# A change to a kernel

A Trainium2 kernel in raw Bass. Each change is traced through the code before it is run; then its result is given, and at the end why.

## The inputs

From the reference program:

~~~python
D_MODEL = 1024
BATCH = 1
SEQ = 512
DEPTH = 1
CHUNK = 64
HEAD_DIM = 64
SB_HEADS = 8
FOX_HEADS = 8
SB_WIDTH = SB_HEADS * HEAD_DIM
FOX_WIDTH = FOX_HEADS * HEAD_DIM
MIX_WIDTH = SB_WIDTH + FOX_WIDTH
FFN_HIDDEN = 2816
Q_BLOCK = 128
N_SUBLAYERS = 3
EPS = 1e-6
IN_COLS = 3 * SB_WIDTH + 4 * FOX_WIDTH + FOX_HEADS
kernel_name = 'hybrid_stickbreak_forgetting_macaron_block'
_drawn_inputs = setup_inputs
def setup_inputs(seed: int = 0) -> dict:
    key = jax.random.key(seed)
    ks = jax.random.split(key, 24)
    f32 = jnp.float32
    def nrm(k, shape, s):
        return jax.random.normal(k, shape, f32) * s
    def gain(k, shape):
        return 1.0 + 0.05 * jax.random.normal(k, shape, f32)
    d = D_MODEL
    return {
        'x': jax.random.normal(ks[0], (BATCH, SEQ, d), f32),
        'c': jax.random.normal(ks[1], (BATCH, d), f32),
        'w_ada': nrm(ks[2], (DEPTH, d, 3 * N_SUBLAYERS * d), 0.5 * d ** -0.5),
        'b_ada': nrm(ks[3], (DEPTH, 3 * N_SUBLAYERS * d), 0.02),
        'g_ffn1': gain(ks[4], (DEPTH, d)),
        'w_ffn1_up': nrm(ks[5], (DEPTH, d, 2 * FFN_HIDDEN), d ** -0.5),
        'w_ffn1_down': nrm(ks[6], (DEPTH, FFN_HIDDEN, d), FFN_HIDDEN ** -0.5),
        'g_mix': gain(ks[7], (DEPTH, d)),
        'w_in': nrm(ks[8], (DEPTH, d, IN_COLS), d ** -0.5),
        'b_forget': 2.0 + 0.5 * jax.random.normal(ks[9], (DEPTH, FOX_HEADS), f32),
        'g_fox_q': gain(ks[10], (DEPTH, HEAD_DIM)),
        'g_fox_k': gain(ks[11], (DEPTH, HEAD_DIM)),
        'g_sb_out': gain(ks[12], (DEPTH, SB_WIDTH)),
        'g_fox_out': gain(ks[13], (DEPTH, FOX_WIDTH)),
        'w_out': nrm(ks[14], (DEPTH, MIX_WIDTH, d), MIX_WIDTH ** -0.5),
        'g_ffn2': gain(ks[15], (DEPTH, d)),
        'w_ffn2_up': nrm(ks[16], (DEPTH, d, 2 * FFN_HIDDEN), d ** -0.5),
        'w_ffn2_down': nrm(ks[17], (DEPTH, FFN_HIDDEN, d), FFN_HIDDEN ** -0.5),
        'g_final': gain(ks[18], (d,)),
    }
def setup_inputs(seed=0):
    import zlib
    import numpy as np
    out = dict(_drawn_inputs(seed))
    spreads = {}
    factors = {'g_ffn1': 7.599,
     'g_mix': 3.992,
     'g_fox_q': 8.0,
     'g_fox_k': 8.0,
     'g_sb_out': 27.889,
     'g_fox_out': 42.478,
     'g_ffn2': 7.903}
    for name, (base, spread) in spreads.items():
        noise = np.random.default_rng([zlib.crc32(name.encode()), seed]).standard_normal(out[name].shape)
        drawn = base * np.exp(spread * noise) if base else spread * noise
        out[name] = __import__('jax').numpy.asarray(drawn.astype(out[name].dtype))
    for name, factor in factors.items():
        out[name] = (out[name] * factor).astype(out[name].dtype)
    return out
~~~

## The kernel

This version passes the check below. Parts that the changes do not touch are left out, as marked.

~~~python
from contextlib import ExitStack
import concourse.bass as bass
from concourse import mybir
ALU = mybir.AluOpType
ACT = mybir.ActivationFunctionType
F32 = mybir.dt.float32
F32R = mybir.dt.float32r
BF16 = mybir.dt.bfloat16
AX_X = mybir.AxisListType.X
EXP_LN_SET = "natural_log_exp_and_others"
P = 128
SEQ = 512
TB = SEQ // P
D = 1024
KC = D // P
FFN = 2816
FC = FFN // P
HD = 64
# ... lines 19 to 23 left out
WS = 1024
K_HALF = FC // 2
K_GROUPS = ((0, 4), (4, 8), (8, K_HALF))
P1, P5, P2, P6, P7, P4, P3 = range(7)
N_DOWN = 7 * 4
# ... lines 29 to 31 left out
LOW_STEPS = ((0, 1), (2,), (), ())
# ... lines 33 to 46 left out
B_LOOP = 2
XR_BANK = (5, 6, 7, 0, 1, 2, 3, 0)
SCALE_A, SCALE_B, SHIFT_A, SHIFT_B = range(4)
ON_PE = (5,)
ADA_SHARES = (4, 4) + (3, 3, 2) * 6
T_UP1 = 0
T_DOWN1 = T_UP1 + 2 * FC
T_MIX = T_DOWN1 + N_DOWN
N_MIX = 4 * 2 + 2 * JOBS + (JOBS - SBJ)
T_OUT = T_MIX + N_MIX
T_UP2 = T_OUT + KC
# ... lines 58 to 64 stand in the diff
    for add, source in enumerate((first, second)) for half in range(2))
RAW = 4
# ... lines 67 to 85 left out
CHUNKS = chunks()
# ... lines 87 to 133 left out
    queue = [(c, part, half) for c, chunk in enumerate(CHUNKS)
             for part in range(2 if chunk[0] == "v" else 1) for half in range(2)]
# ... lines 136 to 142 left out
        c, part, half = queue[0]
# ... lines 144 to 194 left out
        before = units[p - 1] if p else None
# ... lines 196 to 258 left out
):
    ctx = ExitStack()
    with ctx:
        def sem(name):
            return ctx.enter_context(nc.semaphore(name))
# ... lines 264 to 270 left out
        def at(name, shape, dt, offset):
            return nc.alloc_sbuf_tensor_at(name, shape, dt, offset=slab_base + offset)
# ... lines 273 to 279 left out
        w_raw = keep("w_raw", [P, RAW, WS])
# ... lines 281 to 283 left out
        ident = keep("ident", [P, P])
# ... lines 285 to 295 left out
        cond = keep("cond", [P, KC])
# ... lines 297 to 306 left out
        h_offset = top[0]
        h_hi = keep("h_hi", [P, KC, SEQ], F32R)
# ... lines 309 to 315 stand in the diff
        xr = at("xr", [P, KC, SEQ], F32, region + TB * D * 4)
        scale_line = at("scale_line", [P, 2, SEQ], F32, region + 2 * FC * SEQ * 4 + 3 * D * 4)
        vecs = at("vecs", [P, P], F32, region + 109056)
        ada_first = at("ada_first", [P, 4, KC, SEQ], F32, region + 2 * TB * D * 4)
        w2_hi = at("w2_hi", [P, SPLIT, WS], F32R, region)
        w2_lo = at("w2_lo", [P, SPLIT, WS], F32R, region + SPLIT * WS * 4)
        KB = 1024
        combos = [at(f"combo{n}", [P, 2, 4, HALF], F32R, region + 8 * n * KB) for n in range(4)]
        t2, t1, t3, t4 = combos
        hid_offset = region + 68 * KB
        raw_base = [region + 56 * KB, raw_offset, split_offset]
# ... lines 327 to 411 left out
        w_sums = nc.dram_tensor("w_sums", (4 * SEQ, (FC - SEVEN0) * P), F32).ap()
        d_sums = [nc.dram_tensor(f"d_sums{e}", (4, K_HALF * P, SEQ), F32).ap() for e in range(2)]
        bank = [ctx.enter_context(nc.psum_tensor(f"bank{i}", [P, SEQ], F32)) for i in range(8)]
        wf_zero = sem("wf_zero")
        block_in = [[sem(f"block{p}_in{n}") for n in range(KC // 2)] for p in range(4)]
        piece_in, up_in = block_in, block_in[0:3]
        x_in = [sem(f"x_in{tb}") for tb in range(TB)]
        down_in = block_in[3] + [sem("down_in4"), sem("down_in5"), x_in[0]]
# ... lines 420 to 422 left out
        ada_red, amp_done = sem("ada_red"), sem("amp_done")
        rowsel_done, sq_zero = sem("rowsel_done"), sem("sq_zero")
# ... lines 425 to 431 stand in the diff
        vec_turned, vec_cols = sem("vec_turned"), sem("vec_cols")
        cond_ready = sem("cond_ready")
# ... lines 434 to 436 left out
        xn_done, h_hi_done, h_done = sem("xn_done"), sem("h_hi_done"), sem("h_done")
        ada_mul, ada_col, ada_out, coef = sem("ada_mul"), sem("ada_col"), sem("ada_out"), sem("coef")
# ... lines 439 to 466 left out
        sums_made = sem("sums_made")
# ... lines 468 to 478 left out
        out_v = w_out.rearrange("o (k p) n -> (o p) k n", p=P)
        ada_v = w_ada.rearrange("o (k p) n -> (o p) k n", p=P)
        def col(row, n=1):
# ... lines 482 to 486 left out
        def tile8(buf, slot, k=KC):
            return buf[:, slot, 0:WS].rearrange("p (k n) -> p k n", k=KC)[:, 0:k, :]
# ... lines 489 to 522 left out
        def uses(f, q):
            return T_UP2 + 4 * (f - 1) + (2, 1, 3, 4)[q]
        def parts(f, n):
            return 3 * (f - SEVEN0) + n
        def half_of(buf, n, width=HALF):
# ... lines 528 to 548 left out
        def product_bank(e, i, n):
            if (i, n) == (P3, 3):
# ... lines 551 to 554 left out
        def added(e, s):
            return (X_DOWN1, X_DOWN2)[e] + sum(len(parts) for _, parts, _ in SETS[:s]) + (s > 2)
        def last_added(e, n):
            return added(e, len(SETS)) + n
        def chunk_done(e, i, n):
            last = n if (i, n) in ((P3, 2), (P3, 3)) else n | 1
            return t_down[e] + 4 * i + last + 1
# ... lines 562 to 567 stand in the diff
        def turn_place(tb, half):
            return bank[((2, 4), (3, 5), (6, 6), (1, 1))[tb][half]]
# ... lines 570 to 575 left out
        block = ctx.enter_context(nc.Block())
        @block.gpsimd
        def _(pool):
            g = nc.gpsimd
            made = [0]
            def link(ins):
                made[0] += 1
                ins.then_inc(consts, 1)
# ... lines 584 to 601 left out
            def repeat_k(j):
                pool.wait_ge(*k_made(j))
                g.dma_start(k_hh[j % 2][HD:P, 0, :].bitcast(F32), k_hh[j % 2][0:HD, 0, :].bitcast(F32))\
# ... lines 605 to 671 stand in the diff
                pool.wait_ge(k_zero, n + 1)
            pool.wait_ge(h_done, 2 * KC)
            for n, part in enumerate((v_hi[:, :, :, 1, :], v_lo[:, :, :, 1, :], pt_hi[:, :, ZERO_BLOCK, :],
                                      pt_lo[:, :, ZERO_BLOCK, :], f_cum[:])):
                if n == 4:
                    pool.wait_ge(w_used, T_MIX + 2)
                g.memset(part.bitcast(F32), 0.0).then_inc(mix_zero, 1)
                pool.wait_ge(mix_zero, n + 1)
                if n == 0:
                    repeat_k(0)
# ... lines 682 to 691 stand in the diff
            def load_w(t, slot, dst, src):
                sp.wait_ge(w_lo_done, t - RAW + 1)
                sp.dma_start(dst, src).then_inc(w_in_sem[slot], 16)
            def load_up(ffn, base, f, j):
                for half in range(2):
                    load_w(base + 2 * f + half, 2 * j + half, tile8(w_raw, 2 * j + half),
                           up_v[ffn][:, :, bass.ds(f * P + half * FFN, P)])
            def load_up_first(n):
# ... lines 700 to 707 stand in the diff
                  .then_inc(piece_in[p][n], 16)
            def load_piece(p):
                for n in range(KC // 2):
                    load_pair(p, n)
            for tb in range(TB):
                sp.dma_start(x_nat[:, tb, :], x[0, tb * P:(tb + 1) * P, :]).then_inc(x_in[tb], 16)
# ... lines 714 to 723 left out
            sp.dma_start(b_f[:], b_forget.rearrange("o h -> h o")).then_inc(fbias_in, 16)
            sp.dma_start(wf_raw[:], in_v[:, :, 7 * 512:7 * 512 + JOBS]).then_inc(wf_in, 16)
            sp.wait_ge(ada_mul, 2 * KC)
            products = [0]
# ... lines 728 to 736 left out
            def load_down(e, t):
                i, n = divmod(t, 4)
                if e == 0 and t in (0, 2):
                    sp.wait_ge(w_used, 4)
                elif e == 0 and t == 1:
                    sp.wait_ge(w_lo_done, T_DOWN1 - 1)
                elif t >= D_RAW[e]:
                    sp.wait_ge(w_used, t_down[e] + t - D_RAW[e] + 1)
                    if (e, t) == (0, 24):
                        sp.wait_ge(hid_done, 3 * P7 + 3)
                        sp.wait_ge(t_sum, SUMS)
                elif e == 0:
                    sp.wait_ge(w_used, T_DOWN1)
                elif t < 2:
                    sp.wait_ge(w_used, uses(FC - 3, 3))
                elif t < 4:
                    sp.wait_ge(w_used, uses(FC - 1, (0, 2)[t - 2]))
                else:
                    sp.wait_ge(w_used, T_DOWN2)
                    sp.wait_ge(hid_f32, 2 * FC)
                if i in (P1, P2, P4):
                    k_half, c_half = {P1: (0, 0), P2: (1, 0), P4: (1, 1)}[i]
                    k = k_half * K_HALF
                    src = down_v[e][:, k:k + K_HALF, c_half * SEQ + n * P:c_half * SEQ + (n + 1) * P]
# ... lines 761 to 768 stand in the diff
                load_down(0, t)
            def load_mix(t, dst, src):
# ... lines 771 to 776 stand in the diff
                    for part in range(2):
                        t = tile + part
                        load_mix(t, tile4(w_raw, t % RAW), in_v[:, 4 * part:4 * part + 4, c0:c0 + 256])
# ... lines 780 to 788 stand in the diff
            def load_seven(f, q):
                n = f - SEVEN0
                if n == 0:
                    sp.wait_ge(w_used, T_UP2)
                elif n == 1:
                    sp.wait_ge(w_lo_done, T_UP2 + RAW)
                elif n == 2:
                    sp.wait_ge(w_used, T_UP2 + 4)
# ... lines 797 to 803 stand in the diff
                    src = up_v[1][:, 4:KC, FFN + f * P:FFN + (f + 1) * P]
                else:
                    src = sums_v[:, KC * (q - 1):KC * q, n * P:(n + 1) * P]
                sp.dma_start(up_raw[n % 3][q][:].rearrange("p (k n) -> p k n", n=P), src).then_inc(up_in[n % 3][q], 16)
# ... lines 808 to 810 left out
            for t in range(N_DOWN):
                load_down(1, t)
                if t == D_RAW[1]:
                    sp.wait_ge(w_used, T_DOWN2)
                    sp.wait_ge(hid_f32, 2 * FC)
                    sp.dma_start(gfin_row[:], g_final.partition_broadcast(P)).then_inc(gfin_in, 16)
            for tb in range(2):
                sp.wait_ge(y_first, tb + 3)
                sp.wait_ge(y_done, tb + 1)
                sp.dma_start(out[0, tb * P:(tb + 1) * P, :], y[:, tb, :]).then_inc(stored, 16)
            for tb in range(2, TB):
                sp.wait_ge(y_done, tb + 1)
                sp.dma_start(out[0, tb * P:(tb + 1) * P, 0:512], y[:, tb, 0:512]).then_inc(stored, 16)
            sp.wait_ge(stored, 16 * 6)
        @block.tensor
        def _(pe):
# ... lines 827 to 840 left out
            def scale_rest_row():
                pe.wait_ge(scale_rest, KC - ON_PE[SCALE_A])
                mm(bank[4 + SCALE_A][:], ones[:, 0:1].broadcast_to([P, P]), ada_acc[:, SEQ:2 * SEQ],
# ... lines 844 to 850 left out
            def shift_columns(p):
                pe.wait_ge(ada_mul, KC * (p - 1))
                for j in range(4):
# ... lines 854 to 865 stand in the diff
                    mm(bank[b][:].rearrange("p (b n) -> p b n", n=P), ident_bf[:],
                       ident_bf[:].rearrange("p (o n) -> p o n", o=1).broadcast_to([P, 4, P]), start=True, stop=True)
            def turn_x(k):
                if k >= 4:
                    pe.wait_ge(x_upd, k - 3)
                for tb in range(TB):
                    if k == 0:
                        pe.wait_ge(x_in[tb], 16)
                    last = nc.tensor.transpose(bank[k % 4][:, tb * P:(tb + 1) * P],
                                               x_nat[:, tb, k * P:(k + 1) * P], ident[:])
# ... lines 876 to 894 left out
            nc.tensor.transpose(bank[7][:, 0:P], vecs[:], ident[:]).then_inc(vec_turned, 1)
# ... lines 896 to 921 left out
            for k0 in (0, 2):
                for n in range(2):
                    for k in range(k0, k0 + 2):
                        pe.wait_ge(h_done, k + 1)
# ... lines 926 to 935 left out
            for k in range(4, KC):
                pe.wait_ge(h_done, k + 1)
# ... lines 938 to 941 left out
            for n in range(2, 4):
                for k in range(4, KC):
                    last = tile_chunk(T_UP1, n, k, w2_hi, w2_lo)
                last.then_inc(w_used, 1)
            def up_pair(base, f, j, hid0):
                for half in range(2):
# ... lines 948 to 950 left out
                    for k in range(KC):
                        last = three(bank[2 * half + j][:], tile8(w_hi, half)[:, k, :], tile8(w_lo, half)[:, k, :],
                                     h_hi[:, k, :], h_lo[:, k, :], k == 0, k == KC - 1)
                    last.then_inc(w_used, 1)
# ... lines 955 to 963 stand in the diff
                pe.wait_ge(sq_folded, 2 * (s - 1) + h + 1)
                mm(bank[b][:, 0:HALF], ones[:, 0:1].broadcast_to([P, P]), (rstd if s == 1 else ssum)[:, side(h)], start=True, stop=True)\
                    .then_inc((sum_left, sum_done)[h], 1)
            def down_chunk(e, i, n):
                dst = product_bank(e, i, n)
                opens = i in (P1, P5, P6) and n % 2 == 0 or (i, n) == (P3, 3)
                if i in (P2, P7, P4, P3):
                    pe.wait_ge(out_kept, evacuated(e, {P2: 1, P7: 4, P4: 5, P3: 2}[i], (n | 1) + 1))
                elif i == P5 and n == 0:
                    pe.wait_ge(hid_f32, FC * (e + 1))
                elif e == 0 and i == P1:
# ... lines 975 to 980 left out
                for k in range(K_HALF):
                    if n == 0 and k in (0, 4, 8):
                        pe.wait_ge(hid_done, MOVES * e + 3 * i + k // 4 + 1)
                    last = three(dst, d_hi(e, t)[:, k, :], d_lo(e, t)[:, k, :], x_hi[e][i % 2][:, k, :],
                                 x_lo[e][i % 2][:, k, :], opens and k == 0, k == K_HALF - 1, skip=True)
                    if (e, i, n, k) == (1, P3, 3, 5):
# ... lines 987 to 989 left out
                last.then_inc(w_used, 1)
# ... lines 991 to 996 stand in the diff
            pe.wait_ge(wf_split, 1)
# ... lines 998 to 1003 left out
            def first_tiles(i, k, h):
                if k == h == 0:
                    split_ready(T_MIX + i)
# ... lines 1007 to 1020 left out
            for k in range(KC):
                pe.wait_ge(h_done, KC + k + 1)
# ... lines 1023 to 1031 left out
            for step in STEPS:
                kind = step[0]
                if kind == "proj":
# ... lines 1035 to 1047 left out
                    if what == "v":
                        part = t - first_tile
                        for kk in range(2 * half, 2 * half + 2):
                            k = 4 * part + kk
                            for tb in range(TB):
                                dst = bank[tb // 2][:, (tb % 2) * 256:(tb % 2) * 256 + 256]
# ... lines 1054 to 1276 left out
        def _(act):
# ... lines 1278 to 1316 left out
            def moving_high(e, i, j):
                k0, k1 = K_GROUPS[j]
                if i == P1:
                    act.wait_ge(hid_f32, FC * e + k1)
                    act.wait_ge(w_used, uses(FC - 2, 3) if e else 4)
                elif i == P5:
                    act.wait_ge(t_sum, SUMS * e + 1 + j)
                    if e:
                        act.wait_ge(part_done, parts(FC - 1, 3))
                else:
                    if i in t_made:
                        act.wait_ge(t_sum, SUMS * e + t_made[i] + j - 2)
                    act.wait_ge(w_used, t_down[e] + 4 * (i - 1))
                a(x_hi[e][i % 2][:, k0:k1, :], quadrant(e, i)[:, k0:k1, :], ACT.Copy, scale=-1.0 if i == P3 else 1.0)\
                    .then_inc(hid_hi_done, 1)
# ... lines 1332 to 1385 left out
            def keep_fifth(f):
                n = f - SEVEN0
                act.wait_ge(w_used, uses(f, 1))
# ... lines 1389 to 1391 left out
            def silu_left(f):
                act.wait_ge(w_used, uses(f, 0))
# ... lines 1394 to 1398 left out
            def split_first(t, hi):
                act.wait_ge(w_in_sem[t % RAW], landed(t, t % RAW))
                a(hi[:, t % SPLIT, :], w_raw[:, t % RAW, :], ACT.Copy).then_inc(w_hi_done, 1)
# ... lines 1402 to 1406 left out
            def split_up(n):
# ... lines 1408 to 1410 left out
                a((w_hi if n < 2 else w2_hi)[:, n % SPLIT, :], w_raw[:, n, :], ACT.Copy).then_inc(w_hi_done, 1)
# ... lines 1412 to 1414 left out
            def h_first(k):
                act.wait_ge(ada_out, 2 if k < 4 else 4)
# ... lines 1417 to 1419 left out
            def silu_first(f):
                act.wait_ge(w_used, 2 * f + 1)
                act.wait_ge(h_done, KC)
# ... lines 1423 to 1437 left out
            def up_chunk(f):
                for half in range(2):
                    t = 2 * f + half
                    split_hi(t + SPLIT, half, (2 * (f % 2) + half + SPLIT) % RAW)
# ... lines 1442 to 1449 left out
            silu_first(1)
            for f in range(2, FC - 1):
# ... lines 1452 to 1463 stand in the diff
            nc.scalar.preload_act_table_set(EXP_LN_SET)
            down_high(0, 2)
# ... lines 1466 to 1472 left out
                act.wait_ge(sq_folded, 1)
                a(sq_late[:, n, :], xT[:, n, side(1)], ACT.Square).then_inc(sq_done, 1)
# ... lines 1475 to 1481 stand in the diff
                        done = i if n else i - 1
                        for m in range(2):
                            for part, entry in enumerate(SETS):
# ... lines 1485 to 1491 left out
            def mix_first(i):
                act.wait_ge(w_in_sem[(T_MIX + i) % RAW], landed(T_MIX + i, (T_MIX + i) % RAW))
                act.wait_ge(ada_mul, KC * NBLOCK)
                a((w6_hi, w7_hi)[i][:], w_raw[:, (T_MIX + i) % RAW, :], ACT.Copy).then_inc(w_hi_done, 1)
# ... lines 1496 to 1499 left out
            def side_rstd(s, h, b):
                act.wait_ge((sum_left, sum_done)[h], s)
                a(rstd[:, side(h)], bank[b][:, 0:HALF], ACT.Ln, bias=EPS, scale=1.0 / D).then_inc((ln_left, ln_done)[h], 1)
# ... lines 1503 to 1524 left out
            for k in range(KC):
                side_high(1, 1, k)
                if k == 3:
                    t = T_MIX + 2
                    act.wait_ge(w_in_sem[t % RAW], landed(t, t % RAW))
                    act.wait_ge(ada_out, NBLOCK + 2)
                    a(w4_hi[:], w_raw[:, t % RAW, :], ACT.Copy).then_inc(w_hi_done, 1)
# ... lines 1532 to 1535 left out
            for step in STEPS:
# ... lines 1537 to 1556 left out
                elif kind == "evac":
# ... lines 1558 to 1576 left out
                    else:
                        if n >= 2:
                            act.wait_ge(s_done, 5 * (n - 1))
                        for h in range(2):
                            rows = slice(h * HD, (h + 1) * HD)
# ... lines 1582 to 1608 left out
                elif kind == "part":
# ... lines 1610 to 1617 left out
                    else:
                        act.wait_ge(nrm_f32, m + 1)
                        act.wait_ge(s_done, 5 * (n - 1))
                        for h in range(2):
                            rows = slice(h * HD, (h + 1) * HD)
# ... lines 1623 to 1737 left out
            def square_out(tb, half, c0, c1, column):
                src = turn_place(tb, half)[:, c0:c1]
# ... lines 1740 to 1791 left out
        def _(dve):
# ... lines 1793 to 1802 left out
            def moving_sum(e, i, j):
                rows = slice(*K_GROUPS[j])
                (h11, h12), (h21, h22) = ([part[:, rows, :] for part in row] for row in quarter[e])
                if i == P5:
                    dve.wait_ge(hid_f32, FC * e + K_HALF)
                    dve.wait_ge(hid_done, MOVES * e + 1 + j)
                    ins = v.tensor_tensor(h11, h12, h11, ALU.subtract)
                elif i == P6:
                    dve.wait_ge(hid_f32, FC * (e + 1))
                    dve.wait_ge(hid_done, MOVES * e + 6)
                    ins = v.tensor_tensor(h11, h22, h11, ALU.subtract)
                elif i == P4:
                    dve.wait_ge(hid_done, MOVES * e + 9)
                    dve.wait_ge(t_sum, SUMS * e + 4 + j)
                    ins = v.tensor_tensor(h21, h21, h11, ALU.subtract)
                else:
                    dve.wait_ge(t_sum, SUMS * e + 1 + j)
                    ins = v.tensor_tensor(h12, h12, h22, ALU.subtract)
                ins.then_inc(t_sum, 1)
            def moving_low(e, i, j):
                rows = slice(*K_GROUPS[j])
                dve.wait_ge(hid_hi_done, MOVES * e + 3 * i + j + 1)
                lo, full, hi = x_lo[e][i % 2][:, rows, :], quadrant(e, i)[:, rows, :], x_hi[e][i % 2][:, rows, :].bitcast(F32)
                if i == P3:
                    ins = v.scalar_tensor_tensor(lo, full, -1.0, hi, ALU.mult, ALU.subtract)
                else:
                    ins = v.tensor_tensor(lo, full, hi, ALU.subtract)
                ins.then_inc(hid_done, 1)
# ... lines 1831 to 1839 left out
            def last_update(e, n):
                dve.wait_ge(w_used, chunk_done(e, P3, n))
                dve.wait_ge(x_upd, last_added(e, n))
                v.scalar_tensor_tensor(xT[:, n, side(1)], product_bank(e, P3, n), gate_neg[e][:, n:n + 1], xT[:, n, side(1)],
                                       ALU.mult, ALU.add).then_inc(x_upd, 1)
# ... lines 1845 to 1857 left out
            def fold_last(n):
                dve.wait_ge(sq_done, 4 + n)
                dve.wait_ge(sq_added, 6 + n)
                v.tensor_tensor(rstd[:, side(1)], rstd[:, side(1)], sq_late[:, n, :], ALU.add)\
# ... lines 1862 to 1873 stand in the diff
                if k % 2 == 0:
                    dve.wait_ge(piece_in[p][k // 2], 16)
                if k == 0:
                    ins = v.tensor_scalar(ada_acc[:, c0:c0 + SEQ], ada_first[:, p, 0, :], cond[:, 0:1], None, ALU.mult)
                else:
                    dve.wait_ge(ada_mul, KC * (p - 2) + k)
                    ins = v.scalar_tensor_tensor(ada_acc[:, c0:c0 + SEQ], ada_first[:, p, k, :], cond[:, k:k + 1],
                                                 ada_acc[:, c0:c0 + SEQ], ALU.mult, ALU.add)
                ins.then_inc(ada_mul, 1)
            def scale_rest_product(k):
                acc = ada_acc[:, SEQ:2 * SEQ]
                if k == ON_PE[SCALE_A]:
                    dve.wait_ge(piece_in[SCALE_A][k // 2], 16)
                    ins = v.tensor_scalar(acc, ada_first[:, SCALE_A, k, :], cond[:, k:k + 1], None, ALU.mult)
                else:
# ... lines 1889 to 1891 left out
                    ins = v.scalar_tensor_tensor(acc, ada_first[:, SCALE_A, k, :], cond[:, k:k + 1], acc, ALU.mult, ALU.add)
                ins.then_inc(scale_rest, 1)
            def piece_sum(order, c0, b):
                dve.wait_ge(ada_col, order)
                v.tensor_tensor(ada[:, c0:c0 + 4], bank[b][:, 0:4], vcol[:, c0:c0 + 4], ALU.add).then_inc(ada_out, 1)
            def first_amp(half):
                dve.wait_ge(ada_out, half + 2)
# ... lines 1899 to 1907 stand in the diff
                    v.tensor_reduce(small[:, 16 + 4 * half:20 + 4 * half],
                                           bank[4 + half][:].rearrange("p (j n) -> p j n", n=P), AX_X, ALU.add).then_inc(ada_red, 1)
                dve.wait_ge(ada_red, 2 * columns - 8)
                v.tensor_tensor(ada[:, bass.ds(KC * block, KC)], small[:, 16:24], vcol[:, bass.ds(KC * block, KC)], ALU.add)\
                    .then_inc(ada_out, 1)
            def coefficients(s):
                dve.wait_ge(ada_out, 3 * s + 4)
                v.scalar_tensor_tensor(amp[:], ada[:, (3 * s + 1) * KC:(3 * s + 2) * KC], 1.0, col(R_G[s], KC),
                                       ALU.add, ALU.mult).then_inc(coef, 1)
# ... lines 1917 to 1927 left out
            def combo_low(n, dst, src, scale):
                dve.wait_ge(combo_hi, n)
                full, hi = combo_f32[:, src, :, :], dst[:, 0, :, :].bitcast(F32)
                if scale is None:
                    ins = v.tensor_tensor(dst[:, 1, :, :], full, hi, ALU.subtract)
                else:
                    ins = v.scalar_tensor_tensor(dst[:, 1, :, :], full, scale, hi, ALU.mult, ALU.subtract)
                ins.then_inc(combo_done, 1)
# ... lines 1936 to 1951 left out
            def right_gate(f):
                n = f - SEVEN0
                dve.wait_ge(w_used, uses(f, 2))
# ... lines 1955 to 1960 left out
            def left_up(f):
                dve.wait_ge(w_used, uses(f, 3))
# ... lines 1963 to 1983 left out
            def h_low_first(k):
                dve.wait_ge(h_hi_done, k + 1)
                dve.wait_ge(xn_done, k + 1)
                v.tensor_tensor(h_lo[:, k, :], tmp[:, k % 4, :], h_hi[:, k, :].bitcast(F32), ALU.subtract)\
                    .then_inc(h_done, 1)
            def hidden_first(f):
                dve.wait_ge(silu_done, f + 1)
                dve.wait_ge(w_used, 2 * f + 2)
                v.tensor_tensor(hid1[:, f, :], tmp_a[:, f % 2, :], bank[2 + f % 2][:], ALU.mult).then_inc(hid_f32, 1)
            dve.wait_ge(cond_e, 1)
            v.tensor_scalar(cond[:], cond[:], 1.0, None, ALU.add).then_inc(cond_1, 1)
            dve.wait_ge(cond_1, 1)
            v.reciprocal(cond[:], cond[:]).then_inc(cond_r, 1)
            dve.wait_ge(cond_r, 1)
            dve.wait_ge(vec_cols, 1)
            v.tensor_tensor(cond[:], cond[:], col(R_C, KC), ALU.mult).then_inc(cond_ready, 1)
# ... lines 2000 to 2016 left out
            dve.wait_ge(ada_out, 2)
# ... lines 2018 to 2035 left out
            dve.wait_ge(ada_out, 4)
# ... lines 2037 to 2046 left out
            hidden_first(0)
# ... lines 2048 to 2054 stand in the diff
                for half in range(2):
                    one_product()
                    if f < FC - 1:
                        split_lo(T_UP1 + 2 * f + half + SPLIT, half, (2 * (f % 2) + half + SPLIT) % RAW)
                    elif half == 0:
                        down_low(0, 0)
                for _ in range(share - 2):
# ... lines 2062 to 2080 stand in the diff
                dve.wait_ge(hid_f32, FC)
                if s == 2:
# ... lines 2083 to 2092 left out
            wf_k = wf[:, 0:KC * HD].rearrange("p (k n) -> p k n", n=HD)
            v.tensor_copy(wf_k[:, :, 0:JOBS], wf_raw[:]).then_inc(wf_split_hi, 1)
# ... lines 2095 to 2107 stand in the diff
                        for j in SUM_STEPS[i][1][n]:
                            moving_sum(0, SUM_STEPS[i][0], j)
# ... lines 2110 to 2115 stand in the diff
            down_low(0, N_DOWN - 1)
            fold_quarter("x21")
            def low_apart(i, hi, lo):
                dve.wait_ge(w_hi_done, T_MIX + i + 1)
                for c in range(2):
                    last = v.tensor_tensor(lo[c][:], half_of(w_raw[:, (T_MIX + i) % RAW, :], c, WS // 2),
# ... lines 2122 to 2127 left out
            def side_update(s, h):
                dve.wait_ge(*((left_done, s - 1), (w_used, T_UP2))[h])
                n = KC - 1
                v.scalar_tensor_tensor(xT[:, n, side(h)], bank[(1, 3)[h]][:, 0:HALF], gate[:, n:n + 1], xT[:, n, side(h)],
                                       ALU.mult, ALU.add).then_inc((x_left, x_upd)[h], 1)
# ... lines 2133 to 2137 left out
            def side_low(s, h, k):
                dve.wait_ge(*((h_hi_left, KC * (s - 1) + k + 1), (h_hi_done, KC * s + k + 1))[h])
                v.scalar_tensor_tensor(h_lo[:, k, side(h)], h_f32[:, k, side(h)] if s == 2 else tmp[:, k % 4, side(h)],
                                       ada[:, 3 * KC * s + k:3 * KC * s + k + 1], h_hi[:, k, side(h)].bitcast(F32),
                                       ALU.add, ALU.subtract).then_inc((h_left, h_done)[h], 1)
# ... lines 2143 to 2167 left out
            for k in range(1, KC):
                side_normed(1, 1, k)
                side_low(1, 1, k - 1)
                if k == 4:
                    dve.wait_ge(w_hi_done, T_MIX + 3)
# ... lines 2173 to 2177 left out
            for step in STEPS:
# ... lines 2179 to 2206 left out
                elif kind == "evac":
                    ci = step[1]
                    what, n, b, tile = CHUNKS[ci]
                    if what == "v":
                        for half in range(2):
                            n_hi += 1
                            dve.wait_ge(chunk_hi, n_hi)
                            dst = (n % 2, slice(4 * half, 4 * half + 4), slice(0, 3, 2))
# ... lines 2215 to 2223 left out
                    else:
                        n_hi += 1
                        dve.wait_ge(chunk_hi, n_hi)
                        for h in range(2):
                            rows, other = slice(h * HD, (h + 1) * HD), slice((1 - h) * HD, (2 - h) * HD)
# ... lines 2229 to 2236 left out
                elif kind == "scale":
# ... lines 2238 to 2244 left out
                    src = bank[6 if what == "o" else CHUNKS[ci][2]]
# ... lines 2246 to 2252 left out
                elif kind == "part":
# ... lines 2254 to 2259 left out
                    else:
                        dve.wait_ge(nrm_hi, m + 1)
                        for h in range(2):
                            rows, other = slice(h * HD, (h + 1) * HD), slice((1 - h) * HD, (2 - h) * HD)
# ... lines 2264 to 2502 left out
~~~

## The check

Each version is built for the chip and then run in the instruction-level simulator with its race detector on. The run must end, and the outputs must be finite and agree with the reference within bounds. A version can fail by a data race, a semaphore race, a deadlock, NaN or inf, wrong values, a read of memory that it has not written, or a refusal by the build. The simulator fills memory that was never written with NaN and refuses most reads of bytes that still belong to an earlier tile.

## Change 1, to the kernel above

~~~diff
--- before.py
+++ after.py
@@ -58,7 +58,6 @@
 SEVEN0 = 2
 T_DOWN2 = T_UP2 + 2 * SEVEN0 + 4 * (FC - SEVEN0)
 HALF = SEQ // 2
-N_PIECES = 8 * 4
 S2, S1, S3, S4 = range(4)
 DOWN_PIECES = tuple((name, *source, half, add) for name, first, second in (
     (S1, (0, 1), (1, 1)), (S2, (0, 0), (S1, None)), (S3, (0, 0), (0, 1)), (S4, (1, 0), (S2, None)))
@@ -309,7 +308,8 @@
         h_lo = keep("h_lo", [P, KC, SEQ], F32R)
         region = top[0]
         hid1 = at("hid1", [P, FC, SEQ], F32, region + 44 * 1024)
-        ada_w = at("ada_w", [P, 2, D], F32, region + 2 * FC * SEQ * 4)
+        ada_w = [at(f"ada_w{n}", [P, D], F32, region + (88, 92, 22, 26)[n] * 1024)[:] for n in range(4)]
+        ada_other = at("ada_other", [P, D], F32, region + 30 * 1024)
         ada_acc = at("ada_acc", [P, D], F32, region + 2 * FC * SEQ * 4 + 2 * D * 4)
         xr_nat = at("xr_nat", [P, TB, D], F32, region)
         x_nat = at("x_nat", [P, TB, D], F32, region + TB * D * 4)
@@ -425,7 +425,7 @@
         cond_e, cond_1, cond_r = sem("cond_e"), sem("cond_1"), sem("cond_r")
         vec_zero, vec_in, fbias_in, wf_in = sem("vec_zero"), sem("vec_in"), sem("fbias_in"), sem("wf_in")
         w_in_sem = [sem(f"w_loaded{i}") for i in range(RAW)]
-        ada_in = [sem("ada_loaded0"), sem("ada_loaded1")]
+        ada_in = [sem("ada_loaded0"), sem("ada_loaded1"), x_in[1], x_in[2]]
         gfin_in = sem("gfin_in")
         consts = sem("consts")
         w_hi_done, w_lo_done, w_used = sem("w_hi_done"), sem("w_lo_done"), sem("w_used")
@@ -562,6 +562,26 @@
         def down_landed(e, t):
             slot = t % D_RAW[e]
             return 16 * (t // D_RAW[e] + 1) + (0 if slot in (4, 5) else 16) + 64 * e
+        def ada_landed(p):
+            return ada_in[p % 4], 16 * (p // 4 + 1) + (0, 0, 16, 16)[p % 4]
+        def copied(c):
+            return ada_in[c % 3], 16 * (7 * KC // 4 + c // 3 + 1) + (0, 0, 16)[c % 3]
+        def sums_rows(name, r):
+            row = name * SEQ + r * P
+            return w_sums[row:row + P, :]
+        def pieces_rows(src, r):
+            return src[r * P:(r + 1) * P, :]
+        def down_rows(e, k_half, c_half, half):
+            r0 = k_half * K_HALF * P + half * (K_HALF * P // 2)
+            return (w_ffn1_down, w_ffn2_down)[e].rearrange("o k n -> (o k) n")[r0:r0 + K_HALF * P // 2,
+                                                                              c_half * SEQ:(c_half + 1) * SEQ]
+        def down_sum(e, name, half):
+            return d_sums[e][name, half * (K_HALF * P // 2):(half + 1) * (K_HALF * P // 2), :]
+        c0 = SEVEN0 * P
+        width = (FC - SEVEN0) * P
+        w_rows = w_ffn2_up.rearrange("o k n -> (o k) n")
+        gate_a, gate_b = w_rows[0:SEQ, c0:FFN], w_rows[SEQ:D, c0:FFN]
+        up_a, up_b = w_rows[0:SEQ, FFN + c0:2 * FFN], w_rows[SEQ:D, FFN + c0:2 * FFN]
         def x_quarter(where):
             k0, h = x_part[where]
             return xT[:, k0:k0 + 4, side(h)]
@@ -605,67 +625,36 @@
                     .then_inc(k_twice[j % 2], 16)
                 g.dma_start(k_hh[j % 2][0:HD, 1, :].bitcast(F32), k_hh[j % 2][HD:P, 1, :].bitcast(F32))\
                     .then_inc(k_twice[j % 2], 16)
-            c0 = SEVEN0 * P
-            width = (FC - SEVEN0) * P
-            w_rows = w_ffn2_up.rearrange("o k n -> (o k) n")
-            gate_a, gate_b = w_rows[0:SEQ, c0:FFN], w_rows[SEQ:D, c0:FFN]
-            up_a, up_b = w_rows[0:SEQ, FFN + c0:2 * FFN], w_rows[SEQ:D, FFN + c0:2 * FFN]
             pieces = [0]
-            def sums_rows(name, r):
-                row = name * SEQ + r * P
-                return w_sums[row:row + P, :]
-            def pieces_rows(src, r):
-                return src[r * P:(r + 1) * P, :]
-            def one_piece(dst, src, add):
-                n = pieces[0]
-                if n:
-                    pool.wait_ge(sums_made, 16 * n)
-                dst, src = (a.rearrange("p (c n) -> p c n", c=2) for a in (dst, src))
-                if add:
-                    ins = g.dma_start(dst, src, accum_op=ALU.add, max_dma_last_dim=2 * width)
-                else:
-                    ins = g.dma_start(dst, src)
-                ins.then_inc(sums_made, 16)
+            def add_piece(dst, src, last_dim):
+                if pieces[0]:
+                    pool.wait_ge(sums_made, 16 * pieces[0])
+                g.dma_start(dst, src, accum_op=ALU.add, max_dma_last_dim=last_dim).then_inc(sums_made, 16)
                 pieces[0] += 1
             def copied_after(t):
                 pool.wait_ge(w_used, t)
-            upward = ([(S1, up_a, r, False) for r in range(4)] + [(S3, gate_a, r, False) for r in range(4)]
-                      + [(S2, gate_a, r, False) for r in range(4)] + [(S4, gate_b, r, False) for r in range(4)]
-                      + [(S1, up_b, r, True) for r in range(4)] + [(S3, up_a, r, True) for r in range(4)]
-                      + [(S2, S1, r, True) for r in range(4)] + [(S4, S2, r, True) for r in range(4)])
+            upward = ([(S1, up_b, r) for r in range(4)] + [(S3, up_a, r) for r in range(4)]
+                      + [(S2, S1, r) for r in range(4)] + [(S4, S2, r) for r in range(4)])
             begun = [0]
             def up_pieces(count):
-                for name, src, r, add in upward[begun[0]:begun[0] + count]:
-                    one_piece(sums_rows(name, r), sums_rows(src, r) if src in (S1, S2) else pieces_rows(src, r), add)
+                for name, src, r in upward[begun[0]:begun[0] + count]:
+                    pool.wait_ge(*copied({S1: 0, S3: 4, S2: 8, S4: 12}[name] + r))
+                    src = sums_rows(src, r) if src in (S1, S2) else pieces_rows(src, r)
+                    dst, src = (a.rearrange("p (c n) -> p c n", c=2) for a in (sums_rows(name, r), src))
+                    add_piece(dst, src, 2 * width)
                 begun[0] += count
-            down_rows = [w.rearrange("o k n -> (o k) n") for w in (w_ffn1_down, w_ffn2_down)]
             def down_piece(e, name, k_half, c_half, half, add):
-                pool.wait_ge(sums_made, 16 * pieces[0])
-                rows = K_HALF * P // 2
-                dst = d_sums[e][name, half * rows:(half + 1) * rows, :]
-                if c_half is None:
-                    src = d_sums[e][k_half, half * rows:(half + 1) * rows, :]
+                src = down_sum(e, k_half, half) if c_half is None else down_rows(e, k_half, c_half, half)
+                if add:
+                    add_piece(down_sum(e, name, half), src, 2048)
                 else:
-                    r0 = k_half * K_HALF * P + half * rows
-                    src = down_rows[e][r0:r0 + rows, c_half * SEQ:(c_half + 1) * SEQ]
-                if add:
-                    ins = g.dma_start(dst, src, accum_op=ALU.add, max_dma_last_dim=2048)
-                else:
-                    ins = g.dma_start(dst, src)
-                ins.then_inc(sums_made, 16)
-                pieces[0] += 1
-            for n, piece in enumerate(DOWN_PIECES[:12]):
-                copied_after(T_UP1 + 4 + 13 * n // 5)
+                    if pieces[0]:
+                        pool.wait_ge(sums_made, 16 * pieces[0])
+                    g.dma_start(down_sum(e, name, half), src).then_inc(sums_made, 16)
+                    pieces[0] += 1
+            for n, piece in enumerate(DOWN_PIECES):
+                copied_after(T_UP1 + 4 + 3 * n if n < 12 else T_DOWN1 + 1 + 4 * (n - 12))
                 down_piece(0, *piece)
-            for n in range(2):
-                copied_after(T_UP1 + 36 + 3 * n)
-                up_pieces(1)
-            for n, piece in enumerate(DOWN_PIECES[12:]):
-                copied_after(T_DOWN1 + 1 + 3 * n)
-                down_piece(0, *piece)
-            for n in range(4):
-                copied_after(T_DOWN1 + 13 + 3 * n)
-                up_pieces(1)
             pool.wait_ge(w_used, T_MIX)
             for n, part in enumerate((k_l_a[HD:P, 0, :], k_l_a[0:HD, 1, :], k_l_b[HD:P, 0, :], k_l_b[0:HD, 1, :])):
                 g.memset(part.bitcast(F32), 0.0).then_inc(k_zero, 1)
@@ -682,10 +671,11 @@
             up_pieces(2)
             for j in range(1, JOBS):
                 repeat_k(j)
-                up_pieces((3, 4, 3, 2, 5, 2, 5)[j - 1])
-            for n, piece in enumerate(DOWN_PIECES):
-                if n >= 3:
-                    copied_after(T_DOWN2 + 1 + 4 * (n - 14) if n >= 14 else uses(SEVEN0 + 1 + 3 * (n - 3) // 2, 3))
+                up_pieces((3, 3, 2, 1, 3, 1, 1)[j - 1])
+            for n, piece in enumerate([piece for piece in DOWN_PIECES if piece[-1]]):
+                pool.wait_ge(*copied(16 + n))
+                if n >= 2:
+                    copied_after(uses(SEVEN0 + 1 + 3 * (n - 2), 3))
                 down_piece(1, *piece)
         @block.sync
         def _(sp):
@@ -700,8 +690,9 @@
                 c0 = n // 2 * P + n % 2 * FFN
                 sp.dma_start(tile8(w_raw, n), up_v[0][:, :, c0:c0 + P]).then_inc(w_in_sem[n], 16)
             def load_ada(block, k):
-                sp.wait_ge(ada_mul, KC * block + k - 1)
-                sp.dma_start(ada_w[:, k % 2, :], ada_v[:, k, bass.ds(block * D, D)]).then_inc(ada_in[k % 2], 16)
+                p = KC * (block - B_LOOP) + k
+                sp.wait_ge(ada_mul, KC * block + k - 3)
+                sp.dma_start(ada_w[p % 4], ada_v[:, k, block * D:(block + 1) * D]).then_inc(ada_in[p % 4], 16)
             def load_pair(p, n):
                 c0 = (p < 2) * D + p % 2 * SEQ
                 sp.dma_start(ada_first[:, p, 2 * n:2 * n + 2, :], ada_v[:, 2 * n:2 * n + 2, c0:c0 + SEQ])\
@@ -761,8 +752,8 @@
                 else:
                     name = {P5: S1, P6: S2, P7: S3, P3: S4}[i]
                     if n == 0:
-                        sp.wait_ge(sums_made, 16 * ({S1: 4, S2: 8, S3: 12, S4: 18}[name] if e == 0 else
-                                                    N_PIECES + 16 + {S1: 4, S2: 8, S3: 12, S4: 16}[name]))
+                        sp.wait_ge(sums_made, 16 * ({S1: 4, S2: 8, S3: 12, S4: 16}[name] if e == 0 else
+                                                    32 + {S1: 2, S2: 4, S3: 6, S4: 8}[name]))
                     src = d_sums[e][name].rearrange("(k p) n -> p k n", p=P)[:, :, n * P:(n + 1) * P]
                 sp.dma_start(d_raw(e, t), src).then_inc(down_in[t % D_RAW[e]], 16)
             for t in range(N_DOWN):
@@ -771,6 +762,22 @@
                 if t < T_MIX + RAW:
                     sp.wait_ge(w_used, T_DOWN1 + 25 + (t - T_MIX) // 2)
                 load_w(t, t % RAW, dst, src)
+                if T_MIX + 4 <= t < T_MIX + 20:
+                    copy_piece()
+            copies = ([(sums_rows(name, r), pieces_rows(src, r)) for name, src in ((S1, up_a), (S3, gate_a), (S2, gate_a), (S4, gate_b))
+                       for r in range(4)]
+                      + [(down_sum(1, name, half), down_rows(1, k_half, c_half, half))
+                         for name, k_half, c_half, half, add in DOWN_PIECES if not add])
+            copies_begun = [0]
+            def copy_piece():
+                c = copies_begun[0]
+                if c >= 3:
+                    sp.wait_ge(*copied(c - 3))
+                dst, src = copies[c]
+                if c < 16:
+                    dst, src = (a.rearrange("p (c n) -> p c n", c=2) for a in (dst, src))
+                sp.dma_start(dst, src).then_inc(copied(c)[0], 16)
+                copies_begun[0] += 1
             for kind, n, _, tile in CHUNKS:
                 if kind == "v":
                     c0 = (2 if n < 2 else 5) * 512 + (n % 2) * 256
@@ -780,9 +787,10 @@
                 else:
                     c0 = (3 * 512 if n >= SBJ else 0) + (n % SBJ) * P + {"q": 0, "k": 512, "g": 3 * 512}[kind]
                     load_mix(tile, tile8(w_raw, tile % RAW), in_v[:, :, c0:c0 + P])
-            with sp.Fori(0, KC // RAW) as i:
-                for j in range(RAW):
-                    load_w(T_OUT + RAW * i + j, j, tile8(w_raw, j), out_v[:, :, bass.ds((RAW * i + j) * P, P)])
+            for t in range(T_OUT, T_OUT + KC):
+                n = t - T_OUT
+                load_w(t, t % RAW, tile8(w_raw, t % RAW), out_v[:, :, n * P:(n + 1) * P])
+                copy_piece()
             for f in range(SEVEN0):
                 load_up(1, T_UP2, f, f)
             sums_v = w_sums.rearrange("(k p) n -> p k n", p=P)
@@ -797,7 +805,7 @@
                 else:
                     sp.wait_ge(w_used, uses(f - 3, q))
                 if n == 0 and q == 1:
-                    sp.wait_ge(sums_made, 16 * (N_PIECES + 16))
+                    sp.wait_ge(sums_made, 16 * 32)
                 if q == 0:
                     src = up_v[1][:, :, f * P:(f + 1) * P]
                 elif q == 3:
@@ -854,12 +862,12 @@
                     last = mm(bank[4 + p - (p % 2) * 2][:, j:j + 1], ada_acc[:, p % 2 * SEQ + j * P:p % 2 * SEQ + (j + 1) * P],
                               ones[:], start=True, stop=True)
                 last.then_inc(ada_col, 1)
-            def ada_turn(products, read):
-                pe.wait_ge(ada_mul, products)
-                pe.wait_ge(ada_out, read)
+            def ada_turn(m):
+                pe.wait_ge(ada_mul, (m + 3) * KC)
+                pe.wait_ge(ada_out, m + 4)
                 for j in range(KC):
                     last = nc.tensor.transpose(bank[4 + j // 4][:, j % 4 * P:(j % 4 + 1) * P],
-                                               ada_acc[:, j * P:(j + 1) * P], ident[:])
+                                               (ada_acc, ada_other)[m % 2][:, j * P:(j + 1) * P], ident[:])
                 last.then_inc(ada_col, 1)
             def warm(n, b=6):
                 for _ in range(n):
@@ -955,9 +963,9 @@
             turned_blocks = [0]
             for f in range(2, FC):
                 up_pair(T_UP1, f, f % 2, 0)
-                if sum(ADA_SHARES[:f - 1]) % KC == 0:
+                if f > 2 and sum(ADA_SHARES[:f - 2]) % KC == 0:
                     m = turned_blocks[0]
-                    ada_turn((m + 3) * KC, m + 4)
+                    ada_turn(m)
                     turned_blocks[0] += 1
             side_bank = (bank[1][:, 0:HALF], bank[3][:, 0:HALF])
             def side_sum(s, h, b):
@@ -991,6 +999,8 @@
             for i in (P1, P5, P2, P6, P7, P4, P3):
                 for n in range(4):
                     down_chunk(0, i, n)
+                    if (i, n) == (P1, 1):
+                        ada_turn(6)
                     if (i, n) == (P3, 1):
                         side_sum(1, 0, 2)
             pe.wait_ge(ada_out, NBLOCK + 2)
@@ -1452,12 +1462,8 @@
                 up_chunk(f)
                 if 16 <= f < 19:
                     moving_high(0, P1, f - 16)
-                elif f == FC - 2:
-                    moving_high(0, P5, 0)
-                    moving_high(0, P5, 1)
             f = FC - 1
             down_high(0, 0)
-            moving_high(0, P5, 2)
             act.wait_ge(w_used, 2 * f + 1)
             a(tmp_a[:, f % 2, :], bank[f % 2][:], ACT.Silu).then_inc(silu_done, 1)
             down_high(0, 1)
@@ -1475,7 +1481,7 @@
             act.wait_ge(gacc_done, 2)
             for i in (P1, P5, P2, P6, P7, P4, P3):
                 for n in range(4):
-                    if P1 < i < P3:
+                    if i < P3:
                         for j in HIGH_STEPS[n]:
                             moving_high(0, i + 1, j)
                     if n % 2 == 0 and (i or n):
@@ -1862,12 +1868,13 @@
                     .then_inc(sq_folded if n == 3 else sq_added, 1)
             v.memset(vecs[:], 0.0).then_inc(vec_zero, 1)
             v.memset(wf[:].bitcast(F32), 0.0).then_inc(wf_zero, 1)
-            def ada_product(k, source, products):
+            def ada_product(p):
+                k, acc = p % KC, (ada_acc, ada_other)[p // KC % 2]
                 if k == 0:
-                    ins = v.tensor_scalar(ada_acc[:], source, cond[:, 0:1], None, ALU.mult)
+                    ins = v.tensor_scalar(acc[:], ada_w[p % 4], cond[:, 0:1], None, ALU.mult)
                 else:
-                    dve.wait_ge(ada_mul, products)
-                    ins = v.scalar_tensor_tensor(ada_acc[:], source, cond[:, k:k + 1], ada_acc[:], ALU.mult, ALU.add)
+                    dve.wait_ge(ada_mul, KC * B_LOOP + p)
+                    ins = v.scalar_tensor_tensor(acc[:], ada_w[p % 4], cond[:, k:k + 1], acc[:], ALU.mult, ALU.add)
                 ins.then_inc(ada_mul, 1)
             def piece_product(p, k):
                 c0 = p % 2 * SEQ
@@ -1899,9 +1906,6 @@
                 v.scalar_tensor_tensor(amp[:, 4 * half:4 * half + 4], ada[:, KC + 4 * half:KC + 4 * half + 4], 1.0,
                                        vcol[:, R_G[0] + 4 * half:R_G[0] + 4 * half + 4], ALU.add, ALU.mult)\
                     .then_inc(amp_done, 1)
-            def block_product(block, k):
-                dve.wait_ge(ada_in[k % 2], 64 * block + 16 * (k // 2) - 112)
-                ada_product(k, ada_w[:, k % 2, :], KC * block + k)
             def ada_sum(block, columns):
                 dve.wait_ge(ada_col, columns)
                 for half in range(2):
@@ -2048,7 +2052,8 @@
             hidden_first(1)
             products, blocks_made = [0], [0]
             def one_product():
-                block_product(B_LOOP + products[0] // KC, products[0] % KC)
+                dve.wait_ge(*ada_landed(products[0]))
+                ada_product(products[0])
                 products[0] += 1
             for f in range(2, FC):
                 share = ADA_SHARES[f - 2]
@@ -2062,19 +2067,16 @@
                     one_product()
                 if 17 <= f < 20:
                     moving_low(0, P1, f - 17)
-                elif f == FC - 2:
-                    for j in range(3):
-                        moving_sum(0, P5, j)
                 elif f == FC - 1:
                     g0 = 2 * KC
                     dve.wait_ge(ada_out, 5)
                     v.tensor_scalar(gate[:], ada[:, g0:g0 + KC], 0.5, None, ALU.mult).then_inc(gacc_done, 1)
                     v.tensor_scalar(gate_neg[0], ada[:, g0:g0 + KC], -0.5, None, ALU.mult).then_inc(gacc_done, 1)
-                    moving_low(0, P5, 0)
-                    moving_low(0, P5, 1)
+                    for j in range(3):
+                        moving_sum(0, P5, j)
                     down_low(0, 1)
                 hidden_first(f)
-                if products[0] % KC == 0:
+                if f > 2 and sum(ADA_SHARES[:f - 2]) % KC == 0:
                     ada_sum(B_LOOP + blocks_made[0], 5 + blocks_made[0])
                     blocks_made[0] += 1
             def start_squares(s):
@@ -2095,13 +2097,11 @@
             dve.wait_ge(wf_split_hi, 1)
             v.tensor_tensor(wf_k[:, :, 32:32 + JOBS], wf_raw[:], wf_k[:, :, 0:JOBS].bitcast(F32), ALU.subtract)\
                 .then_inc(wf_split, 1)
-            moving_low(0, P5, 2)
             down_low(0, 2)
             for i in (P1, P5, P2, P6, P7, P4):
                 for n in range(4):
-                    if i > P1:
-                        for j in LOW_STEPS[n]:
-                            moving_low(0, i + 1, j)
+                    for j in LOW_STEPS[n]:
+                        moving_low(0, i + 1, j)
                     if 4 * i + n + LEAD < N_DOWN:
                         down_low(0, 4 * i + n + LEAD)
                     if i in SUM_STEPS:
@@ -2110,6 +2110,8 @@
                     if i in ADD_STEPS:
                         for part in ADD_STEPS[i][n]:
                             add_out(0, part, int(i == P2 and part == 1))
+                    if (i, n) == (P1, 2):
+                        ada_sum(B_LOOP + 6, 11)
                     if n == 3 and (i, 2) in SQUARED:
                         fold_quarter(SQUARED[i, 2])
             add_out(0, 6, 0)
~~~

### Trace

1. Hunks in order.
- `N_PIECES` goes.
- `ada_w` becomes four 4 KiB slots at region+88, 92, 22 and 26 KiB. `ada_other` is new at region+30 KiB.
- `ada_in` gains `x_in[1]`, `x_in[2]`.
- Helpers `ada_landed` and `copied` are new, and the row views move to the outer scope.
- Pool keeps the accumulating pieces and the first down set. SP takes 24 plain DRAM copies.
- `load_ada` runs four deep; the SP waits on `sums_made` are renumbered.
- The `T_OUT` loop is unrolled.
- PE `ada_turn(m)` alternates accumulators, one trip later, and turn 6 moves to after down chunk (P1, 1).
- ACT and DVE move the P5 high, low and sum steps later. DVE takes `ada_sum` for block 8 at (P1, 2).

2. Ada load counts. p runs 0..55, 14 loads per semaphore. p=0 waits 16 on `ada_loaded0`. p=2 waits 16+16=32 on `x_in[1]`, whose first 16 came from `x_nat`. p=55 waits 16*14+16=240 on `x_in[2]`. Slot reuse: `ada_mul >= KC*block + k - 3` is 16+p-3, exactly the completion of product p-4. Each semaphore therefore has one ada load in flight, and a full count means landed. At p=2 the x load is already needed by PE; whether SP holds proof of that is part of step 3.

3. Space at 22..34 KiB. `x_nat` covers 16..32 KiB and `ada_first` 32..96 KiB. Could the load of p=2 overwrite `x_nat` before `turn_x(7)` reads it? SP first waits `ada_mul >= 2*KC`, and DVE makes no product before `vec_cols`, which follows PE's transpose of `vecs`. The calls of `turn_x` are in left out lines, so their place before that transpose is not shown. This stays a risk. `ada_other` is first written at p=8, in trip f=4, after `hidden_first` waited on up products, which need the norm of all x; that one closes.

4. Does the later tenant of 22 KiB collide? `x_hi`/`x_lo` placements are left out. P1 is still filled at f=16..19, while P5 has been put after the products. Old P5 filling at f=20 ran beside live `h_hi`, `hid1` and ada buffers, so its storage is outside those; 22..44 KiB fits it, and fits the reason for the delay. `moving_high(0, P5, j)` waits `t_sum >= 1+j`, raised by DVE `moving_sum` at f=21, behind products 54 and 55 in DVE's strict FIFO. Turn 5's read of `ada_other` is covered by DVE's `ada_col` wait at f=19.

5. Turn schedule. Prefix sums of `ADA_SHARES` are 8, 16, 24, 32, 40, 48 at f=4, 7, 10, 13, 16, 19. PE and DVE use the same test, so m=0..5 occur there. PE waits `ada_mul` 24 for m=0 and 72 for m=6; 16+56=72. `ada_sum` waits `ada_col` 5..10, then 11. `ada_out` reaches 4+7=11, meeting `NBLOCK + 2`.

6. Accumulator reuse. p=16 (m=2) starts at f=7 and writes `ada_acc`; turn 0 was read and summed by f=4. p=48 (m=6) starts at f=19; turn 4 was summed at f=16. p=40 (m=5) starts at f=16 and turn 3 was summed at f=13. Ordered on DVE in each case.

7. Banks 4 and 5 during turn 6. Would it clobber down sums? `product_bank` is left out. P1 starts with waits unchanged; had its first chunk been on 4/5, the old code needed a wait before it that covers the last `ada_sum`, and if that wait is on the final `ada_out`, it would now hang. P5 waits `hid_f32, FC*(e+1)`, the wait fitting the last up product's banks 1 and 3. P6 needs `hid_done` 10, raised by `moving_low(0, P6, 0)`, which DVE issues after `ada_sum` at (P1, 2). So a P6 placement on 4/5 is ordered. A P5 placement there would be unordered for n=0, since its lows are issued at (P1, 0) and (P1, 1). Printed lines point away from it but do not close it.

8. Is `ada_acc` at 96..100 KiB safe until turn 6? Down loads waiting only on `w_used >= T_DOWN1` could already run before the old last turn, so none of them can have used those bytes in the passing version. The new window between that turn and (P1, 1) adds P5 writes, most of which formerly ran while `ada_acc` was live too.

9. Down order. ACT now runs `i < P3`, giving P5..P3 in order; DVE gives the same through P4. `hid_hi_done` and `hid_done` still count 3 per product. PE (P1, 0) and (P1, 1) need only P1 data, and turn 6 needs `ada_out` 10, done at f=19. PE later waits for P5 lows, which wait for highs, which wait for `t_sum` 1..3 from f=21. `moving_sum` waits `hid_done` 1..3 from P1. No cycle appears in the printed waits; `HIGH_STEPS` is left out.

10. Pool counts. `DOWN_PIECES` has 4*2*2=16 entries, S1 to S4 at 4, 8, 12, 16, matching the SP waits. The last trigger is `T_DOWN1 + 13`, before chunk 24 is wanted. Upward: 2+3+3+2+1+3+1+1=16, total 32. Then 8 additions: 32+2, 4, 6, 8. Each add waits for all earlier ones, so S2 += S1 reads completed S1.

11. Copies. t=`T_MIX`+4..+19 gives 16, then 8 in the out loop: 24. `copied(0)` waits 16*(14+0+1)=240 after 14 ada loads (224). `copied(2)` waits 256 on `x_in[1]` (16+224+16). c=23 waits 16*(14+7+1)+16=368. `copied(c - 3)` leaves one copy in flight per semaphore. Pool's index r, 4+r, 8+r, 12+r matches the list, and 16+n matches the non-add pieces. The Trainium skill's DMA page asks for a full completion count before a dependent DMA; both copy-to-add pairs and add-to-load pairs have it.

12. Can Pool hang SP? Before `repeat_k(2)` piece c=4 is needed, issued at `T_MIX+8`; before `repeat_k(7)` c=14 at `T_MIX+18`. Two tiles per job, the v tiles and loads that run `RAW` tiles ahead reach these indices before the jobs would stall, though `CHUNKS` order is unseen. SP's own waits depend on weight splits and DMA completion.

13. Names and legality. `c0`, `width` and the row views are evaluated outside; `c0` inside SP is local. DRAM-to-DRAM SP copies have no cast or accumulate, legal on that queue; accumulation stays on Pool. Rows are 5120 or 2048 bytes, so descriptor counts are small. `T_OUT` is 100, so slots equal the old j.

14. Weighing. All counts and both accumulators close. The riskiest new access is the ada load into 22..30 KiB over `x_nat`, with the turn of block 8 in banks 4/5 next. `sp.wait_ge(ada_mul, 2 * KC)` and the P6 `hid_done` wait are the lines that speak for order. No fault follows from the printed lines, so the forecast is a pass, with doubt left by the unseen placements.

Verdict before the run: it passes the check (chance of passing: 73 in 100).

### Result

The version failed with a data race.

~~~text
RaceCondition: Single-core race (core 0)
READ(xr_85) without proper synchronization with prior op WRITE(ada_w2_79) that updates x_in1 to 32, but this READ only waited on x_in1 >= 16. The prior op is SDMA packets on HWDGE queue of SP (qSPDynamicHW) engines 0,1,2,3,4,5,6,7,8,9,10,11,12,13,14,15 (#32 on engine 0).
Prior Instruction I-491 :  SP DMACopy wait:S[ada_mul]>=15 out=[dt.float32@ada_w2_79_set:[[1024, 128], [1, 1024]]] in=[dt.float32@in_w_ada_dram_set+2361344:[[9216, 128], [1, 1024]]] queue=qSPDynamicHW mode=Copy oob_is_err=True cce_op=AluOpType.bypass single_packet=False ant_dge_precooked=True  update:S[x_in1]+=16
Current Instruction I-8752 : ACT Activation wait:S[amp_done]>=2 out=[dt.float32r@h_hi_74_set+2048:[[4096, 128], [1, 512]]] in=[dt.float32@xr_85_set+2048:[[4096, 128], [1, 512]], dt.float32@ada_62_set+4:[[72, 128], [1, 1]], dt.float32@amp_63_set+4:[[8, 128], [1, 1]], 0] func=ActivationFunctionType.Identity  update:S[h_hi_done]++1
~~~

## Why change 1 failed

Another version passed the same check. Against the failing version:

~~~diff
--- before.py
+++ after.py
@@ -692,6 +692,8 @@
             def load_ada(block, k):
                 p = KC * (block - B_LOOP) + k
                 sp.wait_ge(ada_mul, KC * block + k - 3)
+                if p in (2, 3):
+                    sp.wait_ge(h_done, KC)
                 sp.dma_start(ada_w[p % 4], ada_v[:, k, block * D:(block + 1) * D]).then_inc(ada_in[p % 4], 16)
             def load_pair(p, n):
                 c0 = (p < 2) * D + p % 2 * SEQ
~~~

`ada_w[2]` takes region+22 to 26 KiB. `xr` starts at `region + TB * D * 4`, 16 KiB, with 2 KiB per k, so its k=3 and k=4 rows lie inside that slot. `ada_w[3]` covers k=5 and k=6.

`load_ada` for p=2 waits only `ada_mul >= 15` (16+2-3), as I-491 shows. SP's earlier `sp.wait_ge(ada_mul, 2 * KC)` counts products of adaptive weights and does not cover the readers of `xr` for k >= 4. I-8752 on ACT reads `xr` at element offset 2048, which is k=4, to make `h_hi`. It waits `amp_done >= 2`. Its known progress on `x_in1` is 16, the `x_nat` load, whereas I-491's write brings it to 32. Nothing orders the overwrite after the read.

The old `ada_w` began at `2 * FC * SEQ * 4`, 88 KiB, clear of `xr`.

The repair holds p=2 and p=3 behind `sp.wait_ge(h_done, KC)`. `h_low_first(k)` increments `h_done` after waiting `h_hi_done` and `xn_done` at k+1, so the count of 8 follows all eight ACT reads. Later loads follow in SP's order. This cures the race.

The deciding rule is in the code and message: a DMA that overwrites bytes which another engine reads must be ordered after the last reader. On a chip the DMA could replace activations with rows of `w_ada`, giving wrong values (not run).

The trace in hindsight. Step 3 went wrong. It asked whether p=2 "overwrite `x_nat` before `turn_x(7)` reads it", listed only `x_nat` and `ada_first` as tenants, and never tested `xr`. Yet `xr = at("xr", [P, KC, SEQ], F32, region + TB * D * 4)` has the same start and the same 16 KiB as `x_nat`, and is the later tenant. `act.wait_ge(ada_out, 2 if k < 4 else 4)` in `h_first` shows that h for k >= 4 waits on `ada_out`, while the load waits only on `ada_mul`.

Step 3 also placed the norm of all x before the first write of `ada_other`, but did not apply that test to slots 2 and 3, which are filled much earlier. Step 14 then offered `sp.wait_ge(ada_mul, 2 * KC)` as a line that speaks for order. It orders the load after products and gives no bound on reads of `xr` for k >= 4.

The worry in step 7 about banks 4 and 5 was not the fault: the passing version keeps that turn unchanged.

To carry over. When a prefetch buffer moves to a new offset in a hand-placed region, list every `at(...)` tensor whose byte range meets it, and for each that is used earlier find a wait before the DMA that covers that tensor's last reader.
